# A change to a kernel

A Trainium2 kernel in Tile for eight cores. Each change is traced through the code before it is run; then its result is given, and at the end why.

## The inputs

From the reference program:

~~~python
D_MODEL = 1024
BATCH = 1
SEQ = 512
DEPTH = 1
D_CONV = 1024
CONV_K = 31
D_RNN = 1280
LRU_HEADS = 16
LRU_BLOCK = D_RNN // LRU_HEADS
LRU_CONV_K = 4
LRU_C = 8.0
D_FF = ((int(math.ceil(8 * D_MODEL / 3)) + 255) // 256) * 256
IN_SPLITS = (2 * D_CONV, D_RNN, D_RNN, D_MODEL, D_MODEL)
D_IN = sum(IN_SPLITS)
EPS = 1e-6
kernel_name = "hybrid_conformer_conv_rglru_gated_block"
_drawn_inputs = setup_float32
def setup_float32(seed: int = 0) -> dict:
    key = jax.random.key(0)
    ks = jax.random.split(key, 32)
    f32 = jnp.float32
    L = DEPTH
    def nrm(k, shape, fan_in, scale=1.0):
        return jax.random.normal(k, shape, f32) * (scale * fan_in ** -0.5)
    def small(k, shape, s=0.02):
        return jax.random.normal(k, shape, f32) * s
    x = jax.random.normal(ks[0], (BATCH, SEQ, D_MODEL), f32)
    a0 = jax.random.uniform(ks[16], (L, D_RNN), f32, 0.9, 0.999)
    lru_lambda = jnp.log(a0) - jnp.log1p(-a0)
    return {
        "x": x,
        "norm1_g": 1.0 + small(ks[1], (L, D_MODEL)),
        "w_in": nrm(ks[2], (L, D_MODEL, D_IN), D_MODEL),
        "b_in": small(ks[3], (L, D_IN)),
        "conv_dw_w": nrm(ks[4], (L, CONV_K, D_CONV), CONV_K),
        "conv_dw_b": small(ks[5], (L, D_CONV)),
        "conv_ln_g": 1.0 + small(ks[6], (L, D_CONV)),
        "conv_ln_b": small(ks[7], (L, D_CONV)),
        "conv_w_out": nrm(ks[8], (L, D_CONV, D_MODEL), D_CONV),
        "conv_b_out": small(ks[9], (L, D_MODEL)),
        "lru_conv_w": nrm(ks[10], (L, LRU_CONV_K, D_RNN), LRU_CONV_K),
        "lru_conv_b": small(ks[11], (L, D_RNN)),
        "lru_wa": nrm(ks[12], (L, LRU_HEADS, LRU_BLOCK, LRU_BLOCK), LRU_BLOCK),
        "lru_ba": small(ks[13], (L, D_RNN)),
        "lru_wx": nrm(ks[14], (L, LRU_HEADS, LRU_BLOCK, LRU_BLOCK), LRU_BLOCK),
        "lru_bx": small(ks[15], (L, D_RNN)),
        "lru_lambda": lru_lambda,
        "lru_w_out": nrm(ks[17], (L, D_RNN, D_MODEL), D_RNN),
        "w_mix_out": nrm(ks[18], (L, D_MODEL, D_MODEL), D_MODEL),
        "norm2_g": 1.0 + small(ks[19], (L, D_MODEL)),
        "ffn_w1": nrm(ks[20], (L, D_MODEL, D_FF), D_MODEL),
        "ffn_w3": nrm(ks[21], (L, D_MODEL, D_FF), D_MODEL),
        "ffn_w2": nrm(ks[22], (L, D_FF, D_MODEL), D_FF),
        "norm_f_g": 1.0 + small(ks[23], (D_MODEL,)),
    }
def setup_float32(seed=0):
    import zlib
    import numpy as np
    out = dict(_drawn_inputs(seed))
    spreads = {}
    factors = {'norm1_g': 5.179,
     'b_in': 2.971,
     'conv_dw_b': 16.362,
     'conv_ln_g': 40.078,
     'conv_ln_b': 42.212,
     'conv_b_out': 30.379,
     'lru_conv_b': 11.073,
     'lru_ba': 41.321,
     'lru_bx': 35.742,
     'norm2_g': 16.303,
     'norm_f_g': 24.489}
    for name, (base, spread) in spreads.items():
        noise = np.random.default_rng([zlib.crc32(name.encode()), seed]).standard_normal(out[name].shape)
        drawn = base * np.exp(spread * noise) if base else spread * noise
        out[name] = __import__('jax').numpy.asarray(drawn.astype(out[name].dtype))
    for name, factor in factors.items():
        out[name] = (out[name] * factor).astype(out[name].dtype)
    return out
def setup_inputs():
    return {k: jnp.asarray(v).astype(jnp.bfloat16) for k, v in setup_float32(0).items()}
~~~

## The kernel

This version passes the check below. Lines that stand in the diff are not repeated here, as marked.

~~~python
from concourse import bass, mybir
# ... lines 2 to 7 stand in the diff
GROUPS = [list(range(8))]
EPS = 1e-6
def input_shard_spec():
    return {
        "conv_dw_w": (None, None, EIGHT),
        "conv_dw_b": (None, EIGHT),
        "lru_conv_w": (None, None, EIGHT),
        "lru_conv_b": (None, EIGHT),
        "lru_wa": (None, EIGHT, None, None),
        "lru_wx": (None, EIGHT, None, None),
        "lru_ba": (None, EIGHT),
        "lru_bx": (None, EIGHT),
        "lru_lambda": (None, EIGHT),
        "ffn_w1": (None, None, EIGHT),
        "ffn_w3": (None, None, EIGHT),
        "ffn_w2": (None, EIGHT, None),
    }
def bc(ap, dim, n):
    a = ap.unsqueeze(dim)
    shape = list(a.shape)
    shape[dim] = n
    return a.broadcast_to(shape)
def kernel(tc, ins, outs):
    nc = tc.nc
    out = outs[0]
    from contextlib import ExitStack
# ... lines 34 to 48 stand in the diff
            return PS.tile(list(shape), dt, name="ps", tag="ps")
        def mm(o, l, r, start, stop, **kw):
            nc.tensor.matmul(o, lhsT=l, rhs=r, start=start, stop=stop, skip_group_check=True, **kw)
        rcv_g = sb([128, 8, 2, 64], BF, "rcv_g")
        rcv_h = [sb([80, 8, 64], BF, f"rcv_h{h}") for h in range(2)]
        rcv_u = sb([128, 8, 64], BF, "rcv_u")
        rcv_x = [sb([128, 8, 2, 64], BF, f"rcv_x{i}") for i in range(4)]
        rcv_r = sb([128, 8, 64], F32, "rcv_r")
        NP = ((0, 256), (256, 128), (384, 128))
        rcv_f = [sb([128, 8, n], BF, f"rcv_f{i}") for i, (o, n) in enumerate(NP)]
        rcv_o = [sb([128, 8, 256], BF, f"rcv_o{i}") for i in range(2)]
        shared = [rcv_g, *rcv_h, rcv_u, *rcv_x, rcv_r, *rcv_f, *rcv_o]
        cc = es.enter_context(
            tc.collective(replica_groups=GROUPS, shared_outs=[t[:] for t in shared], sems=len(shared))
        )
        nsem = [0]
        def a2a(dst, src):
            s = cc.sems[nsem[0]]
            nsem[0] += 1
            inc = cc.remote_dma_broadcast_einops(dst, src, remote_sem=s, rearrange="R p S f -> S p R f")
            cc.wait_inc(s, inc, acquire=[dst])
        def ag(dst, src):
            s = cc.sems[nsem[0]]
            nsem[0] += 1
            inc = cc.remote_dma_broadcast_einops(dst, src, remote_sem=s, repeat="R p f -> S p R f")
            cc.wait_inc(s, inc, acquire=[dst])
        r1 = sb([8, 128], BF, "r1")
# ... lines 76 to 88 stand in the diff
        nc.gpsimd.memset(U[:, :, 0:32], 0.0)
# ... lines 90 to 113 stand in the diff
            n = 8 // pieces
            for i in range(pieces):
                nc.sync.dma_start(out=t[:, i * n:(i + 1) * n, :],
                                  in_=w_in[:, i * n:(i + 1) * n, bass.ds(pid * per + off, per)])
# ... lines 118 to 125 stand in the diff
        lw = sb([80, 16, 1024], BF, "lw")
        lwv = ins["lru_w_out"][0].rearrange("(r h p) c -> p h r c", p=80, h=2)
# ... lines 128 to 166 stand in the diff
            c = sb([w, n], F32, name)
            nc.vector.tensor_copy(out=c[:], in_=t[:])
            return c
        ss = [sb([128, 1], F32, f"ss{i}") for i in range(4)]
# ... lines 171 to 214 stand in the diff
        t1 = sb([80, 2], F32, "t1")
        t2 = sb([80, 2], F32, "t2")
        lam = cB[:, 4:6]
# ... lines 218 to 229 stand in the diff
            for k in range(4):
# ... lines 231 to 279 stand in the diff
            for j in range(4):
# ... lines 281 to 293 stand in the diff
        for h in range(2):
            nc.vector.tensor_tensor(out=IX[h][:], in0=IX[h][:], in1=V[h][:], op=ALU.mult)
# ... lines 296 to 308 stand in the diff
            gel = sb([80, 512], BF, f"gel{h}")
            nc.scalar.activation(out=gel[:], in_=trg[h][:80, :], func=AF.Gelu_apprx_tanh, bias=cA[:, 2 + h:3 + h])
# ... lines 311 to 343 stand in the diff
        nc.vector.tensor_tensor(out=xc[:], in0=rcv_u[:], in1=bc(mu[:], 1, 8), op=ALU.subtract)
        var = sb([128, 64], F32, "var")
        nc.vector.tensor_tensor(out=mu[:], in0=mu[:], in1=mu[:], op=ALU.mult)
        nc.vector.scalar_tensor_tensor(out=var[:], in0=ps_sq[:, 0:64], scalar=1.0 / 1024, in1=mu[:], op0=ALU.mult,
# ... lines 348 to 353 stand in the diff
        rv = sb([128, 64], F32, "rv")
        nc.vector.reciprocal(out=rv[:], in_=var[:])
        xn = sb([128, 8, 64], BF, "xn")
        un = sb([128, 8, 64], BF, "un")
        for q in range(2):
            k4 = slice(4 * q, 4 * q + 4)
            nc.vector.tensor_tensor(out=xn[:, k4, :], in0=xg[:, k4, :], in1=bc(rv[:], 1, 4), op=ALU.mult)
# ... lines 361 to 366 stand in the diff
        mb = sb([128, 8, 64], BF, "mb")
        nc.vector.tensor_tensor(out=mb[:], in0=v3(ps_b), in1=gate[:, 8:16, :], op=ALU.mult)
        ps_a = ps()
        for c in range(8):
            mm(ps_a[:, c * 64:(c + 1) * 64], bout[:, c * 128:(c + 1) * 128], ones[0:1, 0:64], c == 0, False)
        for q in range(2):
            for k in range(4 * q, 4 * q + 4):
                for c in range(8):
                    mm(ps_a[:, c * 64:(c + 1) * 64], cw[:, k, c * 128:(c + 1) * 128], un[:, k, :], False, k == 7)
        ma = sb([128, 8, 64], BF, "ma")
        for q in range(2):
# ... lines 378 to 397 stand in the diff
            mm(ps_v[:, 0:64], ones[:], sqx[:, r, :], r == 0, r == 7)
        rstd = sb([128, 64], F32, "rstd")
# ... lines 400 to 417 stand in the diff
                ffn_up(fi, (2 * i, 2 * i + 1))
        fT = []
        for fi, (o, n) in enumerate(FT):
            ffn_up(fi, (6, 7))
            s1 = sb([n, 512], F32, f"s1_{fi}")
            s3 = sb([n, 512], BF, f"s3_{fi}")
            f = sb([n, 512], BF, f"fT{fi}")
            nc.vector.tensor_tensor(out=s1[:], in0=up[fi][0][:n, :], in1=rB_[:n, :], op=ALU.mult)
            sl = sb([n, 512], BF, f"sl_{fi}")
            nc.scalar.activation(out=sl[:], in_=s1[:], func=AF.Silu)
            nc.vector.tensor_tensor(out=s3[:], in0=up[fi][1][:n, :], in1=rB_[:n, :], op=ALU.mult)
# ... lines 429 to 439 stand in the diff
            tn = [ps() for _ in range(8 // per)]
            for fi in range(3):
                for s in range(8):
                    for h in range(2):
                        mm(tn[s // per][64 * h:64 * (h + 1), (s % per) * cn:(s % per + 1) * cn],
                           fT[fi][:, s * 64:(s + 1) * 64], w2[fi][:, h * 512 + co:h * 512 + co + cn],
                           fi == 0 and s % per == 0, fi == 2, tile_position=(0, 64 * h))
            for j, t in enumerate(tn):
                o = sf[:, per * j:per * j + per, :]
                i_ = t[:].rearrange("p (b c) -> p b c", b=per)
                if j % 2 == 0:
                    nc.scalar.copy(out=o, in_=i_)
                else:
                    nc.vector.tensor_copy(out=o, in_=i_)
            a2a(rcv_f[nn][:], sf[:])
        ps_p = ps()
        jo = sb([128, 512], BF, "jo")
# ... lines 457 to 464 stand in the diff
        nc.scalar.activation(out=ro[:], in_=ps_p[:, 0:1], func=AF.Sqrt, scale=1.0 / 1024, bias=epst[:])
        nc.vector.reciprocal(out=ro[:], in_=ro[:])
        snd_o = sb([128, 512], BF, "snd_o")
# ... lines 468 to 475 stand in the diff
                eng.dma_start(out=ov[:, :, h * 512 + q * 256:h * 512 + q * 256 + 256],
                              in_=rcv_o[q][64 * h:64 * (h + 1), :, :])
~~~

## The check

Each version is built for the chip and then run in the instruction-level simulator with its race detector on. The run must end, and the outputs must be finite and agree with the reference within bounds. A version can fail by a data race, a semaphore race, a deadlock, NaN or inf, wrong values, a read of memory that it has not written, or a refusal by the build. The simulator fills memory that was never written with NaN and refuses most reads of bytes that still belong to an earlier tile. Tile gives a tile its slot at its first write; tiles of one tag take their slots in the order in which the code first writes them, while other ready work may be reordered; a deadlock over slots is found when the kernel is built.

## Change 1, to the kernel above

~~~diff
--- before.py
+++ after.py
@@ -2,6 +2,7 @@
 from concourse.masks import make_identity
 AF = mybir.ActivationFunctionType
 ALU = mybir.AluOpType
+E = mybir.EngineType
 BF = mybir.dt.bfloat16
 F32 = mybir.dt.float32
 EIGHT = ("core_a", "core_b", "hbm")
@@ -34,15 +35,15 @@
     with ExitStack() as es:
         es.enter_context(nc.allow_low_precision("bf16 activations"))
         es.enter_context(nc.allow_non_contiguous_dma("weight slices"))
-        es.enter_context(tc.manual_schedule(engines={mybir.EngineType.PE, mybir.EngineType.Activation}))
+        es.enter_context(tc.manual_schedule(engines={E.PE, E.Activation, E.DVE, E.Pool}))
         P = es.enter_context(tc.sbuf_pool(name="sb", bufs=1))
         PS = es.enter_context(tc.psum_pool(name="ps", bufs=8))
         reuse = dict(hs="junk0", gel0="junk1", gel1="thg", snd_h0="s8a", snd_h1="s8b",
-                     xc="x0", xg="hT0", xn="hT1", un="hT2", ma="hT3", mb="hT4", squ="hT5", sqx="hT6", x2r="hT7",
+                     xc="x0", xg="a_sb", xn="T0", un="T1", ma="hT3", mb="hT4", squ="u2", sqx="hT6", x2r="hT7",
                      s1_0="x0", s1_1="x1", s1_2="x2", s3_0="hT0", s3_1="hT1", s3_2="hT2", sl_0="hT3", sl_1="hT4",
                      sl_2="s8a", fT0="a_sb", fT1="u2", fT2="s8b", snd_f0="T0", snd_f1="T1", snd_f2="A0",
                      jo="hT5", snd_o="hT1", th00="x0", th01="x1", th10="x2", th11="x3", tha="y0",
-                     snd_g="y1")
+                     snd_g="y1", mw2="U", mw6="junk0", w1_0="w_gab")
         def sb(shape, dt, name):
             return P.tile(shape, dt, name=name, tag=reuse.get(name, name))
         def ps(shape=(128, 512), dt=F32):
@@ -76,13 +77,20 @@
         nc.scalar.dma_start(out=r1[:], in_=ins["norm1_g"][0].rearrange("(k p) -> k p", p=128))
         rA = sb([14, 80], BF, "rA")
         rB = sb([6, 80], BF, "rB")
-        nc.scalar.dma_start(out=rA[4:12, :], in_=ins["lru_conv_w"][0].rearrange("k (h p) -> (k h) p", p=80))
-        nc.scalar.dma_start(out=rA[12:14, :], in_=ins["lru_conv_b"][0].rearrange("(h p) -> h p", p=80))
         rC = sb([34, 128], BF, "rC")
         rD = sb([26, 128], BF, "rD")
         x_sb = [sb([128, 1024], BF, f"x{i}") for i in range(4)]
         for i in range(4):
             nc.sync.dma_start(out=x_sb[i][:], in_=ins["x"][0, i * 128:(i + 1) * 128, :])
+        nc.sync.dma_start(out=rA[4:12, :], in_=ins["lru_conv_w"][0].rearrange("k (h p) -> (k h) p", p=80))
+        nc.sync.dma_start(out=rA[12:14, :], in_=ins["lru_conv_b"][0].rearrange("(h p) -> h p", p=80))
+        pid = nc.sync.partition_id()
+        b_in = ins["b_in"]
+        for j, c in ((0, 2048), (2, 3328)):
+            nc.sync.dma_start(out=rA[j:j + 2, :],
+                              in_=b_in[0, bass.ds(pid * 160 + c, 160)].rearrange("(h p) -> h p", p=80))
+        epst = sb([128, 1], F32, "epst")
+        nc.gpsimd.memset(epst[:], EPS)
         ident = sb([128, 128], BF, "ident")
         make_identity(nc, ident[:])
         U = sb([128, 4, 540], BF, "U")
@@ -90,24 +98,15 @@
         zp = [sb([80, 515], BF, f"zp{h}") for h in range(2)]
         for h in range(2):
             nc.gpsimd.memset(zp[h][:, 0:3], 0.0)
-        pg = nc.gpsimd.partition_id()
-        b_in = ins["b_in"]
-        for j, c in ((0, 2048), (2, 3328)):
-            nc.gpsimd.dma_start(out=rA[j:j + 2, :],
-                                in_=b_in[0, bass.ds(pg * 160 + c, 160)].rearrange("(h p) -> h p", p=80))
+        W4 = sb([128, 4, 8], F32, "W4")
+        nc.gpsimd.memset(W4[:], 0.0)
         for o, n in ((4, "lru_lambda"), (0, "lru_ba"), (2, "lru_bx")):
             nc.gpsimd.dma_start(out=rB[o:o + 2, :], in_=ins[n][0].rearrange("(h p) -> h p", p=80))
+        nc.gpsimd.dma_start(out=rC[0:31, :], in_=ins["conv_dw_w"][0])
+        nc.gpsimd.dma_start(out=rC[31:32, :], in_=ins["conv_dw_b"][:, :])
         wab = [sb([80, 2, 80], BF, n) for n in ("lwa", "lwx")]
         for t, n in zip(wab, ("lru_wa", "lru_wx")):
             nc.gpsimd.dma_start(out=t[:], in_=ins[n][0].rearrange("h i j -> i h j"))
-        nc.gpsimd.dma_start(out=rC[0:31, :], in_=ins["conv_dw_w"][0])
-        nc.gpsimd.dma_start(out=rC[31:32, :], in_=ins["conv_dw_b"][:, :])
-        for j, c in ((32, 0), (33, 1024)):
-            nc.gpsimd.dma_start(out=rC[j:j + 1, :], in_=b_in[:, bass.ds(pg * 128 + c, 128)])
-        nc.gpsimd.dma_start(out=rD[0:2, :], in_=b_in[0, bass.ds(pg * 256 + 4608, 256)].rearrange("(b p) -> b p", p=128))
-        for o, n in ((2, "conv_ln_g"), (10, "conv_ln_b"), (18, "norm2_g")):
-            nc.gpsimd.dma_start(out=rD[o:o + 8, :], in_=ins[n][0].rearrange("(k p) -> k p", p=128))
-        pid = nc.sync.partition_id()
         w_in = ins["w_in"][0].rearrange("(k p) c -> p k c", p=128)
         def win(off, per, name, pieces):
             t = sb([128, 8, per], BF, name)
@@ -118,8 +117,11 @@
             return t
         w_rx = win(2048, 160, "w_rx", 2)
         w_a = win(0, 128, "w_a", 2)
+        for j, c in ((32, 0), (33, 1024)):
+            nc.sync.dma_start(out=rC[j:j + 1, :], in_=b_in[:, bass.ds(pid * 128 + c, 128)])
         w_g = win(1024, 128, "w_g", 2)
         w_rg = win(3328, 160, "w_rg", 2)
+        nc.sync.dma_start(out=rD[0:2, :], in_=b_in[0, bass.ds(pid * 256 + 4608, 256)].rearrange("(b p) -> b p", p=128))
         w_gab = win(4608, 256, "w_gab", 2)
         x_own = sb([64, 1024], BF, "x_own")
         nc.sync.dma_start(out=x_own[:], in_=ins["x"][0, bass.ds(pid * 64, 64), :])
@@ -128,39 +130,33 @@
         for h in range(2):
             for i in range(2):
                 nc.sync.dma_start(out=lw[:, h * 8 + i * 4:h * 8 + i * 4 + 4, :], in_=lwv[:, h, i * 4:(i + 1) * 4, :])
+        bout = sb([1, 1024], BF, "bout")
+        nc.sync.dma_start(out=bout[:], in_=ins["conv_b_out"][:, :])
         cw = sb([128, 8, 1024], BF, "cw")
         cwv = ins["conv_w_out"][0].rearrange("(k p) c -> p k c", p=128)
-        mw = sb([128, 8, 1024], BF, "mw")
+        for i in range(4):
+            nc.sync.dma_start(out=cw[:, i * 2:(i + 1) * 2, :], in_=cwv[:, i * 2:(i + 1) * 2, :])
         mwv = ins["w_mix_out"][0].rearrange("(k p) c -> p k c", p=128)
-        for t, v in ((cw, cwv), (mw, mwv)):
-            for i in range(4):
-                nc.sync.dma_start(out=t[:, i * 2:(i + 1) * 2, :], in_=v[:, i * 2:(i + 1) * 2, :])
-        bout = sb([1, 1024], BF, "bout")
-        nc.sync.dma_start(out=bout[:], in_=ins["conv_b_out"][:, :])
-        w1 = sb([128, 8, 352], BF, "w1")
-        w3 = sb([128, 8, 352], BF, "w3")
-        for i in range(2):
-            for t, n in ((w1, "ffn_w1"), (w3, "ffn_w3")):
-                v = ins[n][0].rearrange("(k p) c -> p k c", p=128)
-                nc.sync.dma_start(out=t[:, i * 4:(i + 1) * 4, :], in_=v[:, i * 4:(i + 1) * 4, :])
-        FT = ((0, 128), (128, 128), (256, 96))
-        w2 = [sb([n, 1024], BF, f"w2_{i}") for i, (o, n) in enumerate(FT)]
-        for t, (o, n) in zip(w2, FT):
-            nc.sync.dma_start(out=t[:], in_=ins["ffn_w2"][0, o:o + n, :])
-        gF = sb([128, 512], BF, "gF")
-        for h in range(2):
-            nc.sync.dma_start(
-                out=gF[h * 64:(h + 1) * 64, :],
-                in_=bc(ins["norm_f_g"][h * 512:(h + 1) * 512], 0, 64),
-            )
-        epst = sb([128, 1], F32, "epst")
-        nc.vector.memset(epst[:], EPS)
+        mwk = [None] * 8
+        def load_mix(k, n):
+            t = sb([128, n, 1024], BF, f"mw{k}")
+            nc.sync.dma_start(out=t[:], in_=mwv[:, k:k + n, :])
+            for i in range(n):
+                mwk[k + i] = t[:, i, :]
+        load_mix(0, 1)
+        load_mix(1, 1)
         warm = sb([128, 1], F32, "warm")
         nc.scalar.activation(out=warm[:], in_=epst[:], func=AF.Sqrt)
         ones = sb([128, 128], BF, "ones")
         nc.vector.memset(ones[:], 1.0)
         pairs = sb([128, 128], F32, "pairs")
         sdel = sb([128, 32], BF, "sdel")
+        nc.vector.tensor_tensor(out=sdel[:], in0=ident[:, 0:32], in1=ident[:, 32:64], op=ALU.add)
+        for j in (2, 3):
+            nc.vector.tensor_tensor(out=sdel[:], in0=sdel[:], in1=ident[:, j * 32:(j + 1) * 32], op=ALU.add)
+        for a in range(2):
+            nc.vector.tensor_tensor(out=pairs[:, a * 64:(a + 1) * 64], in0=ident[:, 0:64], in1=ident[:, 64:128],
+                                    op=ALU.add)
         def turn(rows, n, w, name):
             t = ps((w, n), BF)
             nc.tensor.transpose(t[:], rows[:], ident[:n, :n])
@@ -171,44 +167,74 @@
         rs = [sb([128, 1], F32, f"rs{i}") for i in range(4)]
         dg = [sb([128, 128], BF, f"dg{i}") for i in range(4)]
         junk = [sb([128, 1024], BF, f"junk{i}") for i in range(2)]
-        nc.scalar.activation(out=junk[0][:], in_=x_sb[0][:], func=AF.Square, accum_out=ss[0][:])
-        nc.vector.scalar_tensor_tensor(out=junk[1][:], in0=x_sb[1][:], scalar=1.0, in1=x_sb[1][:],
-                                       op0=ALU.mult, op1=ALU.mult, accum_out=ss[1][:])
-        nc.scalar.activation(out=junk[0][:], in_=x_sb[2][:], func=AF.Square, accum_out=ss[2][:])
-        nc.vector.scalar_tensor_tensor(out=junk[1][:], in0=x_sb[3][:], scalar=1.0, in1=x_sb[3][:],
-                                       op0=ALU.mult, op1=ALU.mult, accum_out=ss[3][:])
-        g1 = turn(r1, 8, 128, "g1")
-        for i in range(4):
+        def sq_act(i):
+            nc.scalar.activation(out=junk[0][:], in_=x_sb[i][:], func=AF.Square, accum_out=ss[i][:])
+        def sq_dve(i):
+            nc.vector.scalar_tensor_tensor(out=junk[1][:], in0=x_sb[i][:], scalar=1.0, in1=x_sb[i][:],
+                                           op0=ALU.mult, op1=ALU.mult, accum_out=ss[i][:])
+        def rsq(i):
             nc.scalar.activation(out=ss[i][:], in_=ss[i][:], func=AF.Sqrt, scale=1.0 / 1024, bias=epst[:])
             nc.vector.reciprocal(out=rs[i][:], in_=ss[i][:])
             nc.vector.tensor_scalar(out=dg[i][:], in0=ident[:], scalar1=rs[i][:], scalar2=None, op0=ALU.mult)
         hT = [sb([128, 512], BF, f"hT{k}") for k in range(8)]
+        def turn_x(half):
+            tk = [ps() for _ in range(4)]
+            for i in range(2):
+                for k in range(8):
+                    c = k % 2 * 256 + i * 128
+                    mm(tk[k // 2][:, c:c + 128], x_sb[half * 2 + i][:, k * 128:(k + 1) * 128],
+                       dg[half * 2 + i][:], i == 0 and k % 2 == 0, True)
+            return [tk[k // 2][:, k % 2 * 256:k % 2 * 256 + 256] for k in range(8)]
+        def evac_x(half, tk):
+            for k in range(8):
+                o = hT[k][:, half * 256:half * 256 + 256]
+                if k % 2 == 0:
+                    nc.scalar.activation(out=o, in_=tk[k], func=AF.Copy, scale=g1[:, k:k + 1])
+                else:
+                    nc.vector.tensor_scalar(out=o, in0=tk[k], scalar1=g1[:, k:k + 1], scalar2=None,
+                                            op0=ALU.mult)
+        def proj(w, c0, m, t=None, ks=range(8), ts=slice(0, 512)):
+            t = ps() if t is None else t
+            for k in ks:
+                mm(t[:m, 0:ts.stop - ts.start], w[:, k, c0:c0 + m], hT[k][:, ts], k == 0, k == 7)
+            return t
+        sq_act(0)
+        sq_dve(1)
+        rsq(0)
+        rsq(1)
+        sq_act(2)
+        g1 = turn(r1, 8, 128, "g1")
         cA = turn(rA, 14, 80, "cA")
-        for kk in range(2):
-            tk = [ps() for _ in range(4)]
-            for i in range(4):
-                for k in range(4):
-                    mm(tk[k][:, i * 128:(i + 1) * 128], x_sb[i][:, (kk * 4 + k) * 128:(kk * 4 + k + 1) * 128],
-                       dg[i][:], i == 0, True)
-            for k in range(4):
-                kx = kk * 4 + k
-                if k % 2 == 0:
-                    nc.scalar.activation(out=hT[kx][:], in_=tk[k][:], func=AF.Copy, scale=g1[:, kx:kx + 1])
-                else:
-                    nc.vector.tensor_scalar(out=hT[kx][:], in0=tk[k][:], scalar1=g1[:, kx:kx + 1], scalar2=None,
-                                            op0=ALU.mult)
+        tkA = turn_x(0)
+        sq_dve(3)
+        rsq(2)
+        rsq(3)
+        evac_x(0, tkA)
         d4 = sb([80, 8, 80], BF, "d4")
         nc.gpsimd.tensor_tensor(out=d4[:], in0=bc(ident[:80, :80], 1, 8), in1=bc(cA[:, 4:12], 2, 80), op=ALU.mult)
-        def proj(w, c0, m):
-            t = ps()
-            for k in range(8):
-                mm(t[:m, :], w[:, k, c0:c0 + m], hT[k][:], k == 0, k == 7)
-            return t
-        trx = [ps(), ps()]
+        for o, n in ((2, "conv_ln_g"), (10, "conv_ln_b"), (18, "norm2_g")):
+            nc.gpsimd.dma_start(out=rD[o:o + 8, :], in_=ins[n][0].rearrange("(k p) -> k p", p=128))
+        half = (slice(0, 256), slice(256, 512))
+        trx = [[ps(), ps()], None]
+        for k in range(4):
+            for h in range(2):
+                proj(w_rx, h * 80, 80, trx[0][h], (k,), half[0])
+        tkB = turn_x(1)
+        evac_x(1, tkB)
+        for k in range(4, 8):
+            for h in range(2):
+                proj(w_rx, h * 80, 80, trx[0][h], (k,), half[0])
+        trx[1] = [ps(), ps()]
         for k in range(8):
             for h in range(2):
-                mm(trx[h][:80, :], w_rx[:, k, h * 80:h * 80 + 80], hT[k][:], k == 0, k == 7)
+                proj(w_rx, h * 80, 80, trx[1][h], (k,), half[1])
+        for q in range(2):
+            nc.scalar.activation(out=zp[0][:, 3 + q * 256:259 + q * 256], in_=trx[q][0][:80, 0:256], func=AF.Identity,
+                                 bias=cA[:, 0:1])
+            nc.vector.tensor_scalar(out=zp[1][:, 3 + q * 256:259 + q * 256], in0=trx[q][1][:80, 0:256],
+                                    scalar1=cA[:, 1:2], scalar2=None, op0=ALU.add)
         cB = turn(rB, 6, 80, "cB")
+        ta = proj(w_a, 0, 128, None, range(0, 3))
         hb = sb([80, 4], F32, "hb")
         nc.vector.tensor_scalar(out=hb[:], in0=cB[:, 0:4], scalar1=0.5, scalar2=None, op0=ALU.mult)
         sp4 = sb([80, 2], F32, "sp4")
@@ -218,12 +244,8 @@
         nc.vector.tensor_scalar(out=t1[:], in0=lam, scalar1=-1.0, scalar2=None, op0=ALU.mult)
         nc.vector.tensor_tensor(out=t1[:], in0=t1[:], in1=lam, op=ALU.min)
         nc.vector.tensor_scalar(out=t2[:], in0=lam, scalar1=-1.0, scalar2=0.0, op0=ALU.mult, op1=ALU.max)
-        nc.scalar.activation(out=zp[0][:, 3:515], in_=trx[0][:80, :], func=AF.Identity, bias=cA[:, 0:1])
-        nc.vector.tensor_scalar(out=zp[1][:, 3:515], in0=trx[1][:80, :], scalar1=cA[:, 1:2], scalar2=None, op0=ALU.add)
         nc.scalar.activation(out=t1[:], in_=t1[:], func=AF.Exp)
         nc.scalar.activation(out=t1[:], in_=t1[:], func=AF.Ln, bias=1.0)
-        nc.vector.tensor_tensor(out=sp4[:], in0=t1[:], in1=t2[:], op=ALU.add)
-        nc.vector.tensor_scalar(out=sp4[:], in0=sp4[:], scalar1=4.0, scalar2=None, op0=ALU.mult)
         xb = [sb([80, 512], BF, f"xb{h}") for h in range(2)]
         for h in range(2):
             t = ps()
@@ -231,49 +253,64 @@
                 mm(t[:80, :], d4[:, 2 * k + h, :], zp[h][:, k:k + 512], k == 0, k == 3)
             nc.vector.tensor_scalar(out=xb[h][:], in0=t[:80, :], scalar1=cA[:, 12 + h:13 + h], scalar2=None,
                                     op0=ALU.add)
-        ta = proj(w_a, 0, 128)
-        th = [[sb([80, 512], F32, f"th{h}{gi}") for gi in range(2)] for h in range(2)]
-        y = [sb([80, 512], F32, f"y{h}") for h in range(2)]
-        T = [sb([80, 512], F32, f"T{h}") for h in range(2)]
-        A = [sb([80, 512], F32, f"A{h}") for h in range(2)]
-        A2 = [sb([80, 512], F32, f"A2{h}") for h in range(2)]
-        for h in range(2):
-            for gi in range(2):
-                t = ps()
-                mm(t[:80, :], wab[gi][:, h, :], xb[h][:], True, True)
-                nc.scalar.activation(out=th[h][gi][:], in_=t[:80, :], func=AF.Tanh, scale=0.5,
-                                     bias=hb[:, 2 * gi + h:2 * gi + h + 1])
-            nc.vector.tensor_scalar(out=y[h][:], in0=th[h][0][:], scalar1=1.0, scalar2=sp4[:, h:h + 1], op0=ALU.add,
-                                    op1=ALU.mult)
-            nc.scalar.activation(out=T[h][:], in_=y[h][:], func=AF.Tanh)
-            nc.scalar.activation(out=A2[h][:], in_=y[h][:], func=AF.Exp, scale=-2.0)
-            nc.scalar.activation(out=A[h][:], in_=y[h][:], func=AF.Exp, scale=-1.0)
+        nc.vector.tensor_tensor(out=sp4[:], in0=t1[:], in1=t2[:], op=ALU.add)
+        nc.vector.tensor_scalar(out=sp4[:], in0=sp4[:], scalar1=4.0, scalar2=None, op0=ALU.mult)
         cC = turn(rC, 34, 128, "cC")
-        a_sb = sb([128, 512], BF, "a_sb")
-        nc.vector.tensor_scalar(out=a_sb[:], in0=ta[:], scalar1=cC[:, 32:33], scalar2=None, op0=ALU.add)
-        hbg = sb([128, 1], F32, "hbg")
-        nc.vector.tensor_scalar(out=hbg[:], in0=cC[:, 33:34], scalar1=0.5, scalar2=None, op0=ALU.mult)
-        tg = proj(w_g, 0, 128)
-        thg = sb([128, 512], BF, "thg")
-        nc.scalar.activation(out=thg[:], in_=tg[:], func=AF.Tanh, scale=0.5, bias=hbg[:])
-        W4 = sb([128, 4, 8], F32, "W4")
-        nc.gpsimd.memset(W4[:], 0.0)
         for g in range(4):
             for j in range(4):
                 n = 8 if j < 3 else 7
                 src = cC[32 * g:32 * (g + 1), (2 - j) % 4:31:4]
                 nc.gpsimd.tensor_scalar(out=W4[32 * j:32 * (j + 1), g, 8 - n:8], in0=src[:, 0:n],
                                         scalar1=0.5, scalar2=None, op0=ALU.mult)
-        nc.vector.tensor_tensor(out=sdel[:], in0=ident[:, 0:32], in1=ident[:, 32:64], op=ALU.add)
-        for j in (2, 3):
-            nc.vector.tensor_tensor(out=sdel[:], in0=sdel[:], in1=ident[:, j * 32:(j + 1) * 32], op=ALU.add)
         cL = sb([128, 4, 8, 32], BF, "cL")
-        nc.vector.tensor_tensor(
+        nc.gpsimd.tensor_tensor(
             out=cL[:].rearrange("p g i c -> p (g i) c"),
             in0=bc(sdel[:], 1, 32),
             in1=bc(W4[:].rearrange("p g i -> p (g i)"), 2, 32),
             op=ALU.mult,
         )
+        hbg = sb([128, 1], F32, "hbg")
+        nc.vector.tensor_scalar(out=hbg[:], in0=cC[:, 33:34], scalar1=0.5, scalar2=None, op0=ALU.mult)
+        th = [[sb([80, 512], F32, f"th{h}{gi}") for gi in range(2)] for h in range(2)]
+        y = [sb([80, 512], F32, f"y{h}") for h in range(2)]
+        T = [sb([80, 512], F32, f"T{h}") for h in range(2)]
+        A = [sb([80, 512], F32, f"A{h}") for h in range(2)]
+        A2 = [sb([80, 512], F32, f"A2{h}") for h in range(2)]
+        V = T
+        IX = [th[h][1] for h in range(2)]
+        def gates(h):
+            for gi in range(2):
+                t = ps()
+                mm(t[:80, :], wab[gi][:, h, :], xb[h][:], True, True)
+                nc.scalar.activation(out=th[h][gi][:], in_=t[:80, :], func=AF.Tanh, scale=0.5,
+                                     bias=hb[:, 2 * gi + h:2 * gi + h + 1])
+        def decay(h):
+            nc.scalar.activation(out=T[h][:], in_=y[h][:], func=AF.Tanh)
+            nc.scalar.activation(out=A2[h][:], in_=y[h][:], func=AF.Exp, scale=-2.0)
+            nc.scalar.activation(out=A[h][:], in_=y[h][:], func=AF.Exp, scale=-1.0)
+        def y_of(h):
+            nc.vector.tensor_scalar(out=y[h][:], in0=th[h][0][:], scalar1=1.0, scalar2=sp4[:, h:h + 1], op0=ALU.add,
+                                    op1=ALU.mult)
+        def ix_of(h):
+            nc.vector.scalar_tensor_tensor(out=IX[h][:], in0=th[h][1][:], scalar=1.0, in1=xb[h][:], op0=ALU.add,
+                                           op1=ALU.mult)
+        def v_of(h):
+            nc.vector.scalar_tensor_tensor(out=V[h][:], in0=A2[h][:], scalar=1.0, in1=T[h][:], op0=ALU.add,
+                                           op1=ALU.mult)
+        gates(0)
+        y_of(0)
+        proj(w_a, 0, 128, ta, range(3, 8))
+        decay(0)
+        gates(1)
+        y_of(1)
+        ix_of(0)
+        a_sb = sb([128, 512], BF, "a_sb")
+        nc.vector.tensor_scalar(out=a_sb[:], in0=ta[:], scalar1=cC[:, 32:33], scalar2=None, op0=ALU.add)
+        tg = proj(w_g, 0, 128)
+        thg = sb([128, 512], BF, "thg")
+        nc.scalar.activation(out=thg[:], in_=tg[:], func=AF.Tanh, scale=0.5, bias=hbg[:])
+        decay(1)
+        v_of(0)
         u2 = sb([128, 512], BF, "u2")
         nc.vector.scalar_tensor_tensor(out=u2[:], in0=thg[:], scalar=1.0, in1=a_sb[:], op0=ALU.add, op1=ALU.mult)
         for g in range(4):
@@ -281,13 +318,8 @@
                 o = U[32 * j:32 * (j + 1), g, 28 + j:540]
                 i_ = u2[32 * g:32 * (g + 1), 0:512 - j]
                 (nc.gpsimd if j == 3 else nc.vector).tensor_copy(out=o, in_=i_)
-        V = T
-        IX = [th[h][1] for h in range(2)]
-        for h in range(2):
-            nc.vector.scalar_tensor_tensor(out=V[h][:], in0=A2[h][:], scalar=1.0, in1=T[h][:], op0=ALU.add,
-                                           op1=ALU.mult)
-            nc.vector.scalar_tensor_tensor(out=IX[h][:], in0=th[h][1][:], scalar=1.0, in1=xb[h][:], op0=ALU.add,
-                                           op1=ALU.mult)
+        ix_of(1)
+        v_of(1)
         for h in range(2):
             nc.scalar.activation(out=V[h][:], in_=V[h][:], func=AF.Sqrt, scale=0.25)
         hs = sb([80, 2, 512], BF, "hs")
@@ -296,13 +328,17 @@
             nc.vector.tensor_tensor_scan(out=hs[:, h, :], data0=A[h][:], data1=IX[h][:], initial=0.0,
                                          op0=ALU.mult, op1=ALU.add)
         trg = [proj(w_rg, 0, 80)]
+        cD = turn(rD, 26, 128, "cD")
+        hbd = sb([128, 2], F32, "hbd")
+        nc.vector.tensor_scalar(out=hbd[:], in0=cD[:, 0:2], scalar1=0.5, scalar2=None, op0=ALU.mult)
         tcv = ps()
         for i in range(8):
             for g in range(4):
                 mm(tcv[32 * g:32 * (g + 1), :], cL[:, g, i, :], U[:, g, 4 * i:4 * i + 512], i == 0, i == 7,
                    tile_position=(0, 32 * g))
+        load_mix(2, 2)
         snd_u = sb([128, 512], BF, "snd_u")
-        nc.vector.tensor_scalar(out=snd_u[:], in0=tcv[:], scalar1=cC[:, 31:32], scalar2=None, op0=ALU.add)
+        nc.scalar.activation(out=snd_u[:], in_=tcv[:], func=AF.Identity, bias=cC[:, 31:32])
         a2a(rcv_u[:], snd_u[:].rearrange("p (s t) -> p s t", s=8))
         trg.append(proj(w_rg, 80, 80))
         for h in range(2):
@@ -311,33 +347,32 @@
             snd_h = sb([80, 512], BF, f"snd_h{h}")
             nc.vector.tensor_tensor(out=snd_h[:], in0=hs[:, h, :], in1=gel[:], op=ALU.mult)
             a2a(rcv_h[h][:], snd_h[:].rearrange("p (s t) -> p s t", s=8))
-        cD = turn(rD, 26, 128, "cD")
-        hbd = sb([128, 2], F32, "hbd")
-        nc.vector.tensor_scalar(out=hbd[:], in0=cD[:, 0:2], scalar1=0.5, scalar2=None, op0=ALU.mult)
+        load_mix(4, 2)
+        load_mix(6, 2)
         snd_g = sb([128, 8, 2, 64], BF, "snd_g")
         tha = sb([128, 2, 512], BF, "tha")
-        for gi in range(2):
+        def gate_out(gi):
             t = proj(w_gab, gi * 128, 128)
             nc.scalar.activation(out=tha[:, gi, :], in_=t[:], func=AF.Tanh, scale=0.5, bias=hbd[:, gi:gi + 1])
             nc.vector.tensor_scalar(out=snd_g[:, :, gi, :], in0=tha[:, gi, :].rearrange("p (s t) -> p s t", s=8),
                                     scalar1=0.5, scalar2=0.5, op0=ALU.mult, op1=ALU.add)
+        gate_out(0)
         f2 = lambda t: t[:].rearrange("p s h t -> p s (h t)")
-        a2a(f2(rcv_g), f2(snd_g))
         gate = rcv_g[:].rearrange("p r b t -> p (r b) t")
         squ = sb([128, 8, 64], BF, "squ")
         nc.scalar.activation(out=squ[:], in_=rcv_u[:], func=AF.Square)
         ps_mu = ps()
         for r in range(8):
             mm(ps_mu[:, 0:64], ones[:], rcv_u[:, r, :], r == 0, r == 7)
+        ps_sq = ps()
+        for r in range(8):
+            mm(ps_sq[:, 0:64], ones[:], squ[:, r, :], r == 0, r == 7)
         ps_b = ps()
         def lru_out(h):
             for r in range(8):
                 for c in range(8):
                     mm(ps_b[:, c * 64:(c + 1) * 64], lw[:, h * 8 + r, c * 128:(c + 1) * 128], rcv_h[h][:, r, :],
                        h == 0 and r == 0 and c == 0, h == 1 and r == 7)
-        ps_sq = ps()
-        for r in range(8):
-            mm(ps_sq[:, 0:64], ones[:], squ[:, r, :], r == 0, r == 7)
         mu = sb([128, 64], F32, "mu")
         nc.vector.tensor_scalar(out=mu[:], in0=ps_mu[:, 0:64], scalar1=1.0 / 1024, scalar2=None, op0=ALU.mult)
         xc = sb([128, 8, 64], BF, "xc")
@@ -348,6 +383,8 @@
                                        op1=ALU.subtract)
         nc.vector.tensor_scalar(out=var[:], in0=var[:], scalar1=0.0, scalar2=None, op0=ALU.max)
         nc.scalar.activation(out=var[:], in_=var[:], func=AF.Sqrt, bias=epst[:])
+        gate_out(1)
+        a2a(f2(rcv_g), f2(snd_g))
         nc.scalar.activation(out=warm[:], in_=epst[:], func=AF.Silu)
         xg = sb([128, 8, 64], BF, "xg")
         nc.vector.tensor_tensor(out=xg[:], in0=xc[:], in1=bc(cD[:, 2:10], 2, 64), op=ALU.mult)
@@ -361,6 +398,23 @@
             nc.vector.tensor_tensor(out=xn[:, k4, :], in0=xn[:, k4, :], in1=bc(cD[:, 10 + 4 * q:14 + 4 * q], 2, 64),
                                     op=ALU.add)
             nc.scalar.activation(out=un[:, k4, :], in_=xn[:, k4, :], func=AF.Silu)
+        FT = ((0, 128), (128, 128), (256, 96))
+        w1k, w3k = [], []
+        for i in range(2):
+            for lst, n, nm in ((w1k, "ffn_w1", "w1"), (w3k, "ffn_w3", "w3")):
+                v = ins[n][0].rearrange("(k p) c -> p k c", p=128)
+                t = sb([128, 4, 352], BF, f"{nm}_{i}")
+                nc.sync.dma_start(out=t[:], in_=v[:, i * 4:(i + 1) * 4, :])
+                lst += [t[:, k, :] for k in range(4)]
+        w2 = [sb([n, 1024], BF, f"w2_{i}") for i, (o, n) in enumerate(FT)]
+        for t, (o, n) in zip(w2, FT):
+            nc.sync.dma_start(out=t[:], in_=ins["ffn_w2"][0, o:o + n, :])
+        gF = sb([128, 512], BF, "gF")
+        for h in range(2):
+            nc.sync.dma_start(
+                out=gF[h * 64:(h + 1) * 64, :],
+                in_=bc(ins["norm_f_g"][h * 512:(h + 1) * 512], 0, 64),
+            )
         v3 = lambda t: t[:].rearrange("p (c t) -> p c t", c=8)
         lru_out(0)
         lru_out(1)
@@ -378,20 +432,21 @@
             k4 = slice(4 * q, 4 * q + 4)
             nc.vector.tensor_tensor(out=ma[:, k4, :], in0=v3(ps_a)[:, k4, :], in1=gate[:, k4, :], op=ALU.mult)
             nc.vector.tensor_tensor(out=ma[:, k4, :], in0=ma[:, k4, :], in1=mb[:, k4, :], op=ALU.add)
-        ps_x = ps()
+        ps_x = [ps() for _ in range(4)]
         for c in range(8):
-            mm(ps_x[:, c * 64:(c + 1) * 64], x_own[:, c * 128:(c + 1) * 128], ident[:64, :64], c == 0, False)
+            mm(ps_x[c // 2][:, c % 2 * 64:c % 2 * 64 + 64], x_own[:, c * 128:(c + 1) * 128], ident[:64, :64], c % 2 == 0,
+               False)
         snd_x = [sb([128, 2, 64], BF, f"snd_x{i}") for i in range(4)]
         sqx = sb([128, 8, 64], BF, "sqx")
         for i in range(4):
-            c2 = slice(2 * i, 2 * i + 2)
-            for c in (2 * i, 2 * i + 1):
+            for c in range(2):
                 for k in range(8):
-                    mm(ps_x[:, c * 64:(c + 1) * 64], mw[:, k, c * 128:(c + 1) * 128], ma[:, k, :], False, k == 7)
-            nc.vector.tensor_tensor(out=snd_x[i][:], in0=v3(ps_x)[:, c2, :], in1=bc(cD[:, 18 + 2 * i:20 + 2 * i], 2, 64),
-                                    op=ALU.mult)
+                    mm(ps_x[i][:, c * 64:(c + 1) * 64], mwk[k][:, (2 * i + c) * 128:(2 * i + c + 1) * 128], ma[:, k, :],
+                       False, k == 7)
+            xq = ps_x[i][:, 0:128].rearrange("p (c t) -> p c t", c=2)
+            nc.vector.tensor_tensor(out=snd_x[i][:], in0=xq, in1=bc(cD[:, 18 + 2 * i:20 + 2 * i], 2, 64), op=ALU.mult)
             ag(rcv_x[i][:].rearrange("p r c t -> p r (c t)"), snd_x[i][:].rearrange("p c t -> p (c t)"))
-            nc.scalar.activation(out=sqx[:, c2, :], in_=v3(ps_x)[:, c2, :], func=AF.Square)
+            nc.scalar.activation(out=sqx[:, 2 * i:2 * i + 2, :], in_=xq, func=AF.Square)
         x2r = sb([128, 8, 64], BF, "x2r")
         ps_v = ps()
         for r in range(8):
@@ -400,18 +455,16 @@
         nc.scalar.activation(out=rstd[:], in_=ps_v[:, 0:64], func=AF.Sqrt, scale=1.0 / 1024, bias=epst[:])
         nc.vector.reciprocal(out=rstd[:], in_=rstd[:])
         ag(rcv_r[:], rstd[:])
-        nc.scalar.copy(out=x2r[:], in_=v3(ps_x))
+        for i in range(4):
+            nc.scalar.copy(out=x2r[:, 2 * i:2 * i + 2, :], in_=ps_x[i][:, 0:128].rearrange("p (c t) -> p c t", c=2))
         nc.scalar.activation(out=warm[:], in_=epst[:], func=AF.Silu)
-        for a in range(2):
-            nc.gpsimd.tensor_tensor(out=pairs[:, a * 64:(a + 1) * 64], in0=ident[:, 0:64],
-                                    in1=ident[:, 64:128], op=ALU.add)
         rB_ = rcv_r[:].rearrange("p r t -> p (r t)")
         up = [[ps(), ps()] for _ in FT]
         def ffn_up(fi, cs):
             o, n = FT[fi]
-            for w, t in zip((w1, w3), up[fi]):
+            for w, t in zip((w1k, w3k), up[fi]):
                 for c in cs:
-                    mm(t[:n, :].rearrange("p (r t) -> p r t", r=8), w[:, c, o:o + n], rcv_x[c // 2][:, :, c % 2, :],
+                    mm(t[:n, :].rearrange("p (r t) -> p r t", r=8), w[c][:, o:o + n], rcv_x[c // 2][:, :, c % 2, :],
                        c == 0, c == 7)
         for i in range(3):
             for fi in range(3):
@@ -429,11 +482,12 @@
             nc.vector.tensor_tensor(out=f[:], in0=sl[:], in1=s3[:], op=ALU.mult)
             fT.append(f)
         nc.scalar.activation(out=warm[:], in_=epst[:], func=AF.Sqrt)
-        ps_o = ps()
-        for h in range(2):
-            for q in range(4):
-                mm(ps_o[64 * h:64 * (h + 1), q * 128:(q + 1) * 128], x2r[:, 4 * h + q, :], ident[:], q == 0, False,
-                   tile_position=(0, 64 * h))
+        ps_o = [ps() for _ in NP]
+        for (co, cn), t in zip(NP, ps_o):
+            for h in range(2):
+                for q in range(co // 128, (co + cn) // 128):
+                    mm(t[64 * h:64 * (h + 1), q * 128 - co:q * 128 - co + 128], x2r[:, 4 * h + q, :], ident[:],
+                       q * 128 == co, False, tile_position=(0, 64 * h))
         for nn, (co, cn) in enumerate(NP):
             sf = sb([128, 8, cn], BF, f"snd_f{nn}")
             per = 512 // cn
@@ -457,8 +511,8 @@
         so = [sb([128, 1], F32, f"so{i}") for i in range(len(NP))]
         for nn, (co, cn) in enumerate(NP):
             for r in range(8):
-                mm(ps_o[:, co:co + cn], ident[:], rcv_f[nn][:, r, :], False, r == 7)
-            nc.scalar.activation(out=jo[:, co:co + cn], in_=ps_o[:, co:co + cn], func=AF.Square, accum_out=so[nn][:])
+                mm(ps_o[nn][:, 0:cn], ident[:], rcv_f[nn][:, r, :], False, r == 7)
+            nc.scalar.activation(out=jo[:, co:co + cn], in_=ps_o[nn][:, 0:cn], func=AF.Square, accum_out=so[nn][:])
         for nn in range(len(NP)):
             mm(ps_p[:, 0:1], pairs[:], so[nn][:], nn == 0, nn == len(NP) - 1)
         ro = sb([128, 1], F32, "ro")
@@ -468,8 +522,10 @@
         ov = out[0].rearrange("(r t) c -> t r c", t=64)
         for q in range(2):
             cs = slice(q * 256, q * 256 + 256)
-            nc.vector.scalar_tensor_tensor(out=snd_o[:, cs], in0=ps_o[:, cs], scalar=ro[:], in1=gF[:, cs],
-                                           op0=ALU.mult, op1=ALU.mult)
+            for (co, cn), t in zip(NP, ps_o):
+                if q * 256 <= co < q * 256 + 256:
+                    nc.vector.scalar_tensor_tensor(out=snd_o[:, co:co + cn], in0=t[:, 0:cn], scalar=ro[:],
+                                                   in1=gF[:, co:co + cn], op0=ALU.mult, op1=ALU.mult)
             ag(rcv_o[q][:], snd_o[:, cs])
             for h in range(2):
                 eng = nc.sync if h == 0 else nc.scalar
~~~

### Trace

**Step 1. Hunks.**
- `E` is a new module name; `manual_schedule` now lists PE, Activation, DVE and Pool.
- `reuse`: `xg`→`a_sb`, `xn`→`T0`, `un`→`T1`, `squ`→`u2`, `mw2`→`U`, `mw6`→`junk0`, `w1_0`→`w_gab`.
- Small loads move: `rA` to sync; `rC[32:34]` and `rD[0:2]` to sync; the rest of `rD` later on gpsimd. `epst` and `W4` memsets move to early Pool.
- `mw` splits into `mw0`, `mw1`, `mw2`, `mw4`, `mw6`; `w1`/`w3` split into halves and load late; `sdel` and `pairs` move early onto DVE.
- The norm and transpose run in two token halves (`turn_x`, `evac_x`); `proj` gains `t`, `ks`, `ts`; `trx` becomes four banks.
- The gate section is split into helpers; `cL` moves to Pool; `snd_u` moves to ACT.
- `cD` moves up; `gate_out(1)` and the `rcv_g` exchange move after `var`; `ps_sq` precedes `lru_out`.
- `ps_x` becomes four tiles, `ps_o` three.

**Step 2. Does a four-engine program order create a cycle by itself?** Executing the code line by line satisfies every data dependence, so a cycle needs a slot whose old tile is still used after the new tile's first write. Each re-tagged chain, in code order:
- `a_sb`: last read by `u2`; then `xg`, last read by `xn`; then `fT0`.
- `T0`/`T1`: they hold `V`, last read by `in1=V[h][:]` before the scan; then `xn`/`un`; then `snd_f0`/`snd_f1`.
- `u2`: last read by the `U` copies; then `squ`; then `fT1`.
- `U`: last read by the `tcv` matmuls; `load_mix(2, 2)` stands after them.
- `junk0`: squares, then `hs`, last read by `snd_h1`; `load_mix(6, 2)` follows that loop.
- `w_gab`: last read by `gate_out(1)`; `w1_0` is loaded after the `un` loop.
- `hT*`: `gate_out(1)` still reads all eight. The first re-users are `mb` (`hT4`) and `ma` (`hT3`), both later. `squ` and `xc` come earlier, yet sit in `u2` and `x0`.
- `x0`: `x_sb[0]`, `th00` (last read in `y_of(0)`), `xc`, `s1_0`. `y0`/`y1`: `decay` finishes before `tha` and `snd_g`.

Every new first write stands after the old last access.

**Step 3. Do eight PSUM slots suffice?** First trips: `g1`, `cA`, `tkA` (4), then `trx[0]` (2), which is eight at most even without releases. `tkB` needs four: `tkA` is drained by `evac_x(0, tkA)`, placed earlier, so six are live. `trx[1]` gives at most eight with `tkB`. Middle: `ta` stays live across `xb`, `cC` and four gate tiles, each drained at once. Later: `ps_a`, `ps_b`, `ps_x` (4) make six, and `ps_b` is drained by `mb`. `up` takes six after the four `x2r` copies. `ps_o` takes three as DVE drains `up` through `s1` and `s3`. Trip `nn=0` has `per=2`, so four `tn` with three `ps_o` make seven; `nn=1` and `nn=2` have two each after the earlier ones are copied out. `ps_p` fits too. No writer waits on its own later instruction.

**Step 4. Do the shared start flags lose data?** `turn_x`: with `i=0, k=0` the start clears bank `tk[0]`; `k=1` writes columns 256:384 without start, where the bits are clear, so it overwrites. With `i=1`, columns 128:256 and 384:512 likewise. Last, `k=7, i=1` goes to `tk[3]` columns 384:512. The Trainium skill's PSUM page states that a matmul without `first_mm` overwrites where the bit is clear, and that one `first_mm` clears the whole bank in the quadrants written. The view `k % 2 * 256` of width 256 therefore holds tokens `half*256` onward, matching `hT[k][:, half*256:...]`.

In `evac_x` ACT reads columns 0:256 of a bank whose other half DVE reads. Is that a bank conflict? Even two reads collide on this chip. The two accesses lie in one PSUM tile, however, and Tile orders any two engines on one bank of a tensor, so the cost is time only.

**Step 5. Partial projections.** For `trx[0]`, `k=0` starts, `k=1..3` follow, `tkB` intervenes in other banks, and `k=4..7` end with `k == 7`. Width is `ts.stop - ts.start` = 256. The `zp` writes cover 3:259 and 259:515, and Pool fills 0:3; the taps read `k:k + 512`, up to 515. `ta` runs `range(0, 3)` then `range(3, 8)`, one start in all. All 512 columns of `hT` exist by then, since `evac_x(1, tkB)` precedes.

**Step 6. Who writes the moved operands?** `rA` rows 0:2, 2:4, 4:12, 12:14 are all loaded before `cA`. `rC` rows 0:31, 31, 32, 33 precede `cC`. `rD` rows 0:2, 2:10, 10:18, 18:26 precede `cD`, which now stands after the gpsimd loads. `epst` is set before `warm` and `rsq`. `ident` precedes `sdel` and `pairs`. `g1` is assigned before `evac_x` is called. `mwk` fills 0, 1, 2–3, 4–5, 6–7, so no `None` remains. `w1k` and `w3k` get two groups of four, and `w[c][:, o:o + n]` indexes 0..7.

**Step 7. Operand legality.** `cL` on Pool reads `sdel` and `W4`, both SBUF, and writes SBUF; no PSUM is touched. The `W4` pieces land in partitions 32j from `cC` partitions 32g, and the page on GPSIMD in the Trainium skill warns that consecutive Pool instructions do not order its cores. Tile supplies the waits on `W4`. `snd_u` on ACT reads PSUM with bias `cC[:, 31:32]`, a [128,1] operand. The early DVE `pairs` and `sdel` inputs start in the same quadrant.

**Step 8. Are the gate formulas intact?** `ix_of` adds 1 and multiplies by `xb`; `v_of` adds 1 to `A2` and multiplies by `T`; both run for h = 0 and 1 before the Sqrt. `sp4` is finished before `y_of(0)`, and `decay(0)` precedes `v_of(0)`. Nothing is dropped.

**Step 9. Split accumulators.** `ps_x[c // 2]` starts at even `c`; odd `c` overwrites columns 64:128. The mix then adds, i = 3 using columns 768:1024 of `mwk[k]`. `ps_o`: tile 0 takes q = 0, 1 with a start at q = 0; tile 1 takes q = 2; tile 2 takes q = 3. Each h half starts separately, in distinct quadrants. The later identity adds cover all 128 partitions in columns 0:cn. The end loop takes co = 0 for q = 0 and co = 256, 384 for q = 1, filling all of `snd_o`.

**Step 10. Exchanges.** There are 14 buffers in `shared` (1+2+1+4+1+3+2... with `rcv_u` and `rcv_g` one each). Calls: u, h0, h1, g, four x, r, three f, two o, also 14. The order is the same on each core, and each send precedes its wait. `rcv_g` is sent after both `gate_out` calls and first read by `mb`, afterwards.

**Step 11. Space.** Removed: 16384 + 2·5632 = 27648 bytes. Added: 2048 + 2048 + 4096 + 2048 (growth of `junk0`) + 3·2816 = 18688. The total shrinks.

**Step 12. Weighing.** No fault is met. The riskiest new access is the DMA of `mw2` into the bytes of `U`, closed by `load_mix(2, 2)` standing after the last `tcv` matmul, with Tile holding the slot until those reads end. Next is the late `gate_out(1)` reading `hT`, closed by `mb` coming after it. The remaining doubt is how the builder orders sync DMAs beside four fixed queues. The forecast is a pass.

Verdict before the run: it passes the check (chance of passing: 85 in 100).

### Result

The version passed the check.

## Why change 1 passed

A near version deadlocked:

~~~text
concourse.bass_interp.DeadlockException: Deadlock detected!
Tile ps_309 (needed by I-317, InstMatmult from kernel.py::52) is waiting for a slot of tag 'ps' (without tag= or offset=, a tile's tag is its name) of pool 'ps' (bufs=8); all of that tag's slots are held by ps_293, ps_294, ps_303, ps_304, ps_305, ps_306, ps_307, ps_308.
Tile mw2_550 (needed by I-551, InstDMACopy from kernel.py::143) is waiting for a slot of tag 'U' of pool 'sb' (bufs=1); all of that tag's slots are held by U_146.
Tile w1_0_650 (needed by I-651, InstDMACopy from kernel.py::406) is waiting for a slot of tag 'w_gab' of pool 'sb' (bufs=1); all of that tag's slots are held by w_gab_178.
[cut]
~~~

From that version to this one:

~~~diff
--- before.py
+++ after.py
@@ -40,5 +40,5 @@
         PS = es.enter_context(tc.psum_pool(name="ps", bufs=8))
         reuse = dict(hs="junk0", gel0="junk1", gel1="thg", snd_h0="s8a", snd_h1="s8b",
-                     xc="x0", xg="hT0", xn="hT1", un="hT2", ma="hT3", mb="hT4", squ="hT5", sqx="hT6", x2r="hT7",
+                     xc="x0", xg="a_sb", xn="T0", un="T1", ma="hT3", mb="hT4", squ="u2", sqx="hT6", x2r="hT7",
                      s1_0="x0", s1_1="x1", s1_2="x2", s3_0="hT0", s3_1="hT1", s3_2="hT2", sl_0="hT3", sl_1="hT4",
                      sl_2="s8a", fT0="a_sb", fT1="u2", fT2="s8b", snd_f0="T0", snd_f1="T1", snd_f2="A0",
@@ -179,17 +179,18 @@
         hT = [sb([128, 512], BF, f"hT{k}") for k in range(8)]
         def turn_x(half):
-            tk = [ps() for _ in range(8)]
+            tk = [ps() for _ in range(4)]
             for i in range(2):
                 for k in range(8):
-                    mm(tk[k][:, i * 128:(i + 1) * 128], x_sb[half * 2 + i][:, k * 128:(k + 1) * 128],
-                       dg[half * 2 + i][:], i == 0, True)
-            return tk
+                    c = k % 2 * 256 + i * 128
+                    mm(tk[k // 2][:, c:c + 128], x_sb[half * 2 + i][:, k * 128:(k + 1) * 128],
+                       dg[half * 2 + i][:], i == 0 and k % 2 == 0, True)
+            return [tk[k // 2][:, k % 2 * 256:k % 2 * 256 + 256] for k in range(8)]
         def evac_x(half, tk):
             for k in range(8):
                 o = hT[k][:, half * 256:half * 256 + 256]
                 if k % 2 == 0:
-                    nc.scalar.activation(out=o, in_=tk[k][:, 0:256], func=AF.Copy, scale=g1[:, k:k + 1])
+                    nc.scalar.activation(out=o, in_=tk[k], func=AF.Copy, scale=g1[:, k:k + 1])
                 else:
-                    nc.vector.tensor_scalar(out=o, in0=tk[k][:, 0:256], scalar1=g1[:, k:k + 1], scalar2=None,
+                    nc.vector.tensor_scalar(out=o, in0=tk[k], scalar1=g1[:, k:k + 1], scalar2=None,
                                             op0=ALU.mult)
         def proj(w, c0, m, t=None, ks=range(8), ts=slice(0, 512)):
~~~

The place that decides is the second half of the transposes. `trx[0]` holds two PSUM slots across `turn_x(1)`: it runs `k` 0 to 3 before it, and its `k` 4 to 7 matmuls stand after `evac_x(1, tkB)`. With `[ps() for _ in range(4)]` six of the eight slots are live.

The near version took eight tiles for `tkB`, ten in all. The message agrees: ps_293 and ps_294 fit `trx[0]` and ps_303 to ps_308 the first six of `tkB` (likely; eight matmuls of `range(4)` by two `h` fit the id gap). The seventh, ps_309, waits on a slot that only later matmuls on the same ordered engine free. `mw2` on `U` and `w1_0` on `w_gab` likely queue behind it.

The other differing line mattered as well. With `squ="hT5"`, `squ` would wait for `gate_out(1)` to finish reading `hT[5]`, while that stands on PE after the `ps_sq` matmuls that need `squ`. `squ="u2"` breaks this cycle. That cycle alone was not run, and the printed message does not name it.

The rule, from the message and the code: a tile needs a free slot at its first write, so an engine in fixed order must not need a slot that only its own later instruction frees.

The trace in hindsight. The forecast was right. Step 3 decided it: two `trx[0]` tiles plus four of `tkB` are "six are live", and the near version's count was ten. Step 2 closed the other risk: `squ` and `xc` sit in `u2` and `x0`, so the late `gate_out(1)` still finds every `hT`. Step 12 named `mw2` in `U` as riskiest, although the near version failed on the PSUM count. The sums recount: 14 exchanges, 27648 bytes removed, 18688 added. Step 7 rested on Tile waiting for `W4` between Pool cores; the pass settles step 10 in the simulator. It does not show whether the simulator models the Pool cores apart, and nothing is shown about the chip. It also settles step 12's doubt about the sync DMA order here.

To carry over. When engines are put in fixed program order and an accumulation is split around other work, count the PSUM tiles live at the split against `bufs`. For each re-used tag, check that no later read of the old tile stands behind work that needs the new one.
